# A change to a kernel

A Trainium2 kernel in raw Bass. Each change is traced through the code before it is run; then its result is given, and at the end why.

## The inputs

From the reference program:

~~~python
D_MODEL = 2048
BATCH = 1
SEQ = 256
DEPTH = 2
GLA_H = 4
GLA_DK = 64
GLA_DV = 128
GLA_GATE_RANK = 16
GLA_GATE_TAU = 16.0
GLA_CHUNK = 16
SSD_DINNER = 512
SSD_HD = 64
SSD_H = SSD_DINNER // SSD_HD
SSD_G = 2
SSD_N = 128
SSD_CONV = 4
SSD_CONV_DIM = SSD_DINNER + 2 * SSD_G * SSD_N
SSD_CHUNK = 64
MLA_H = 4
MLA_NOPE = 128
MLA_ROPE = 64
MLA_QK = MLA_NOPE + MLA_ROPE
MLA_V = 128
MLA_Q_LORA = 384
MLA_KV_LORA = 128
DIL_H = 4
DIL_HD = 128
DIL_CONFIGS = ((128, 1), (512, 4), (2048, 16))
DIL_MAX_W = 2048
Q_BLOCK = 128
ROPE_THETA = 10000.0
EPS = 1e-6
D_MIX = GLA_H * GLA_DV + SSD_DINNER + MLA_H * MLA_V + DIL_H * DIL_HD
IN_WIDTHS = (GLA_H * GLA_DV, SSD_DINNER, MLA_H * MLA_V, DIL_H * DIL_HD,
             GLA_H * GLA_DK, GLA_H * GLA_DK, GLA_H * GLA_DV, GLA_GATE_RANK,
             SSD_CONV_DIM, SSD_H,
             MLA_Q_LORA, MLA_KV_LORA, MLA_ROPE,
             DIL_H * DIL_HD, DIL_H * DIL_HD, DIL_H * DIL_HD)
N_IN = sum(IN_WIDTHS)
def setup_inputs(seed: int = 0) -> dict:
    key = jax.random.key(seed)
    ks = jax.random.split(key, 24)
    def nrm(k, shape, scale):
        return jax.random.normal(k, shape, jnp.float32) * scale
    def gain(k, n):
        return 1.0 + nrm(k, (DEPTH, n), 0.02)
    x = nrm(ks[0], (BATCH, SEQ, D_MODEL), 1.0)
    offs = jax.random.randint(ks[1], (BATCH, 1), 0, SEQ, dtype=jnp.int32)
    positions = offs + jnp.arange(SEQ, dtype=jnp.int32)[None, :]
    dt0 = jnp.exp(jax.random.uniform(ks[2], (DEPTH, SSD_H), jnp.float32, math.log(1e-3), math.log(1e-1)))
    return {
        'x': x,
        'positions': positions,
        'ln_g': gain(ks[3], D_MODEL),
        'w_in': nrm(ks[4], (DEPTH, D_MODEL, N_IN), D_MODEL ** -0.5),
        'w_out': nrm(ks[5], (DEPTH, D_MIX, D_MODEL), D_MIX ** -0.5),
        'gla_gate_w2': nrm(ks[6], (DEPTH, GLA_GATE_RANK, GLA_H * GLA_DK), GLA_GATE_RANK ** -0.5),
        'gla_gate_b': nrm(ks[7], (DEPTH, GLA_H * GLA_DK), 0.1),
        'gla_norm_g': gain(ks[8], GLA_DV),
        'ssd_conv_w': nrm(ks[9], (DEPTH, SSD_CONV, SSD_CONV_DIM), SSD_CONV ** -0.5),
        'ssd_conv_b': nrm(ks[10], (DEPTH, SSD_CONV_DIM), 0.02),
        'ssd_dt_bias': dt0 + jnp.log(-jnp.expm1(-dt0)),
        'ssd_A_log': jnp.log(jax.random.uniform(ks[11], (DEPTH, SSD_H), jnp.float32, 1.0, 16.0)),
        'ssd_D': 1.0 + nrm(ks[12], (DEPTH, SSD_H), 0.1),
        'ssd_norm_g': gain(ks[13], SSD_DINNER),
        'mla_q_norm_g': gain(ks[14], MLA_Q_LORA),
        'mla_kv_norm_g': gain(ks[15], MLA_KV_LORA),
        'mla_w_uq': nrm(ks[16], (DEPTH, MLA_Q_LORA, MLA_H * MLA_QK), MLA_Q_LORA ** -0.5),
        'mla_w_ukv': nrm(ks[17], (DEPTH, MLA_KV_LORA, MLA_H * (MLA_NOPE + MLA_V)), MLA_KV_LORA ** -0.5),
        'mla_q_head_g': gain(ks[18], MLA_QK),
        'mla_k_head_g': gain(ks[19], MLA_QK),
        'dil_q_g': gain(ks[20], DIL_HD),
        'dil_k_g': gain(ks[21], DIL_HD),
    }
def setup_inputs(seed=0):
    import zlib
    import numpy as np
    out = dict(_drawn_inputs(seed))
    spreads = {}
    factors = {'gla_gate_b': 3.525,
     'gla_norm_g': 7.82,
     'ssd_conv_b': 3.194,
     'ssd_norm_g': 4.186,
     'mla_q_norm_g': 8.0,
     'mla_kv_norm_g': 8.0,
     'mla_q_head_g': 8.0,
     'mla_k_head_g': 8.0,
     'dil_q_g': 8.0,
     'dil_k_g': 8.0}
    for name, (base, spread) in spreads.items():
        noise = np.random.default_rng([zlib.crc32(name.encode()), seed]).standard_normal(out[name].shape)
        drawn = base * np.exp(spread * noise) if base else spread * noise
        out[name] = jnp.asarray(drawn.astype(out[name].dtype))
    for name, factor in factors.items():
        out[name] = (out[name] * factor).astype(out[name].dtype)
    return out
~~~

## The kernel

This version passes the check below. Parts that the changes do not touch are left out, as marked.

~~~python
from contextlib import ExitStack
import numpy as np
import concourse.bass as bass
from concourse import mybir
ALU = mybir.AluOpType
ACT = mybir.ActivationFunctionType
AX = mybir.AxisListType
F32 = mybir.dt.float32
F32R = mybir.dt.float32r
U8 = mybir.dt.uint8
I32 = mybir.dt.int32
P = 128
S, D, DEPTH = 256, 2048, 2
T = S // P
# ... lines 15 to 42 left out
BLOCKS = [("u", N_GATE + c, WB) for c in (0, 1024, 1536, 2048, 512, 2560)]
# ... lines 44 to 60 left out
for _, _, _w in BLOCKS:
    for _ in range(UPB):
        UNIT_AT.append(UNIT_AT[-1] + P * UK * _w)
PROJ = [("q", k, MLA_H * MLA_QK) for k in range(MLA_QL // P)] + [("kv", MLA_QL // P, MLA_H * (MLA_NOPE + MLA_V))]
for _, _, _w in PROJ:
# ... lines 66 to 68 left out
for _n in range(UNITS):
    STREAM.append(_n)
    STREAM += [UNITS + j for j, (_which, _, _) in enumerate(PROJ) if _n == {"q": Q_AT, "kv": KV_AT}[_which]]
# ... lines 72 to 76 left out
PIECE_BASE = [sum(map(len, PIECES[:l])) for l in range(DEPTH + 1)]
# ... lines 78 to 88 left out
def tables():
# ... lines 90 to 97 left out
    taps = sum(((far >= 0) & (far <= w) & (far % d == 0)).astype(np.float32) for w, d in DIL_CONFIGS)
# ... lines 99 to 109 left out
def unit_order(w_in, w_out, w_uq, w_ukv):
    blocks = [
        (w_out if kind == "out" else w_in)[:, k0 * P:(k0 + UK) * P, c0:c0 + w]
        .reshape(DEPTH, UK, P, w).transpose(0, 2, 1, 3).reshape(DEPTH, -1)
        for kind, c0, w in BLOCKS for k0 in range(0, KT, UK)]
# ... lines 115 to 128 left out
PE_AT |= {"gla out": 45, "ssd cum": 50, "ssd gcol": 54, "ssd CB": 56,
          "ssd xs": 62, "mla cT": 64, "mla q 0": Q_AT, "mla q 1": Q_AT, "mla kv 0": KV_AT,
          "mla kv 1": KV_AT, "ssd Y": 76, "ssd yb": 81, "mla rT": 87, "mla S 0": 89, "mla PT 0": 92,
          "mla S 1": 93, "mla O 0": 94, "mla PT 1": 96, "mla O 1": 98, "dil S 0": 99,
          "dil PT 0": 102, "dil S 1": 103, "dil O 0": 104, "dil PT 1": 106, "dil O 1": 108,
          "yT 2": 110, "yT 3": 114}
LAST_READER = {"gla lr": ("act", "gla lr"), "gla z": ("dve", "gla la"),
               "gla level 0": ("act", "gla cross"), "gla out": ("dve", "gla o"),
               "ssd xs": ("dve", "ssd xdt"),
               "ssd cum": ("dve", "ssd row"), "ssd gcol": ("act", "ssd gcol"), "ssd CB": ("dve", "ssd CB"), "ssd Y": ("dve", "ssd yT"), "ssd yb": ("act", "ssd y"),
               "mla cT": ("dve", "mla cT"), "mla rT": ("act", "mla rT")}
LAST_READER |= {f"gla level {n}": ("dve", f"gla merge {n}") for n in range(1, 8)}
LAST_READER |= {f"mla {w} {t}": ("act", f"mla {w} {t}") for w in ("q", "kv") for t in range(2)}
for _m in ("mla", "dil"):
    for _i in range(2):
        LAST_READER |= {f"{_m} S {_i}": ("dve", f"{_m} max {_i}"), f"{_m} PT {_i}": ("act", f"{_m} PT {_i}"),
# ... lines 145 to 151 stand in the diff
X_LOAD = [6, 7, 8, 9]
X_STATS = [12, 13]
CONSTS_LOAD = 10
ROWS_LOAD = [60, 61, 62, 63]
PARAMS_LOAD = [20, 4]
ORDER = {
    "pe":
        "gla lr, gla z, gla level 0, gla level 1, gla level 2, gla level 3, gla level 4, gla level 5, "
        "gla level 6, gla level 7, gla out, ssd cum, ssd gcol, ssd CB, ssd xs, "
        "mla cT, ssd Y, ssd yb, mla rT, "
        "mla S 0, mla PT 0, mla S 1, mla O 0, mla PT 1, mla O 1, dil S 0, dil PT 0, dil S 1, dil O 0, "
        "dil PT 1, dil O 1, yT 2, yT 3",
    "act":
        "x rs sum, evac 0, evac 1, gla lr, gla abs, gla exp, gla ln, evac 2, gla E 0, gla E 1, "
        "gla E 2, gla cross, gla E 3, gla E 4, evac 3, gla E 5, gla E 6, gla E 7, evac 4, ssd abs, ssd exp, "
# ... lines 167 to 173 stand in the diff
        "gla W 2, gla merge 1, gla D 4, gla W 3, gla merge 2, gla D 5, gla W 4, gla merge 3, gla D 6, gla W 5, "
# ... lines 175 to 183 stand in the diff
        "x rs mean, x rs, gla rs mean, gla rs, mla crs mean, mla crs, mla rs 0 mean, mla rs 0, mla rs 1 mean, "
        "mla rs 1, dil rs 0 mean, dil rs 0, dil rs 1 mean, dil rs 1, ssd rs mean, ssd rs",
}
ORDER = {e: names.split(", ") for e, names in ORDER.items()}
def build(nc, xT_d, x_d, pos_d, cols_d, w_d, params_d, gla_w2, gla_b,
          consts_d, masks_d, out_d):
    ctx = ExitStack()
    with ctx:
        def sb(name, shape, dt=F32):
            return ctx.enter_context(nc.sbuf_tensor(name, shape, dt))
        def sem(name):
            return ctx.enter_context(nc.semaphore(name))
# ... lines 196 to 209 left out
        row_d = nc.dram_tensor("ssd_rows", (SSD_H, S), F32, kind="Internal").ap()
        posi = sb("posi", [P, T], I32)
        posf = sb("posf", [P, T])
        param, at = {}, 0
        param_rows = sb("param_rows", [P, sum(PARAM_WIDTHS.values())])
        for k, n in PARAM_WIDTHS.items():
            param[k] = param_rows[:, at:at + n]
            at += n
# ... lines 218 to 222 left out
        fold = sb("fold", [P, S * 4])
        st = sb("st", [P, 161])
        sth = sb("sth", [P, 64])
        ar = sb("arena", [P, 7704])
# ... lines 227 to 246 left out
        def A(start, size, pat=None, **k):
            v = ar[:, start:start + size]
            return v.rearrange(pat, **k) if pat else v
# ... lines 250 to 252 left out
        alrT = A(7192, S)
        qT = o[:, 2, 0, :].rearrange("p (a s) -> p a s", a=2)
        kT = o[:, 2, 1, :].rearrange("p (a s) -> p a s", a=2)
        acc = o[:, 3].rearrange("p r (t a q) -> p r t a q", t=T, a=2)
        GT = two(A(0, 512), 2)
        Dl = [A(512, 512), A(1024, 512)]
        Wl = [A(1536, 512), A(2048, 512)]
        Ql = [A(6168 + 512 * i, 512, "p (r t a s) -> p r t a s", r=2, t=T, a=2) for i in range(2)]
        cross = A(2560, 512, "p (r a q) -> p r a q", r=2, a=2)
        la = two(A(3072, 512), 2)
        lt = two(A(3584, 512), 2)
        xc = two(A(4096, 8 * (S + 3)), 8)
        xdt = two(A(4096, 1024), 2)
        CBm = two(A(256, 768), 2)
# ... lines 267 to 276 stand in the diff
            return u[:, f // 4, COL["xbc"] + (f % 4) * S:COL["xbc"] + (f % 4 + 1) * S]
        conv4 = [u[:, t, COL["xbc"]:COL["xbc"] + 4 * S] for t in range(2)]
        bsq = u[:, :, COL["cq"]:COL["cq"] + SSD_DI]
        def ssd_yT(f):
            return u[:, f // 2, COL["cq"] + f % 2 * S:COL["cq"] + (f % 2 + 1) * S]
        mqk = u[:, :, 0:8 * MLA_QK].rearrange("p t (h d) -> p t h d", h=8)
        mv = u[:, :, 1536:2048]
        msq = [A(c, MLA_QK) for c in (32, 1024, 1216, 5120, 5312, 5504, 5696, 5888)]
        mtmp = [A(i * 512, 512, "p (t h d) -> p t h d", t=T, h=8) for i in range(4)]
        mqT, mkT = two(A(0, 1024), 4), two(A(1024, 1024), 4)
        mrT = A(2048, 1024, "p (a b s) -> p a b s", a=2, b=2)
        mrr = A(2048, 1024, "p (t h d) -> p t h d", t=T, h=8)
        Pb, PT = two(A(4096, 768), 2), two(A(4864, 768), 2)
        gate = two(A(3072, 1024), 2)
        dqk = u[:, :, COL["dq"]:COL["dq"] + 1024].rearrange("p t (h d) -> p t h d", h=8)
        dv = u[:, :, COL["dv"]:COL["dv"] + 512]
        dsq = A(5632, 1024, "p (t h d) -> p t h d", t=T, h=4)
        dtmp = [A(5632 + i * 512, 512, "p (t h d) -> p t h d", t=T, h=4) for i in range(4)]
        dqT, dkT = two(A(5632, 1024), 4), two(A(6656, 1024), 4)
# ... lines 296 to 302 left out
        mx, nm, sm, ri = stat(124, 4), stat(128, 4), (stat(132, 4), stat(140, 4)), stat(136, 4)
        nv, dots = stat(144, 8), stat(153, 8)
        mss, mrs, dss, drs = (sth[:, 16 * i:16 * i + 16] for i in range(4))
        acc_ps = ctx.enter_context(nc.psum_tensor("gemm", [P, 2, T, WB], F32))
        pair = ctx.enter_context(nc.psum_tensor("pairs", [P, 2, 2, 512], F32))
        cols_in, small_in, consts_in, gate_in, params_in, out_written = (
            sem(k) for k in ("cols_in", "small_in", "consts_in", "gate_in", "params_in", "out_written"))
        XT_PARTS = ((0, 1), (1, 2), (2, 4), (4, 8), (8, 12), (12, 16))
        xT_in = [sem(f"xT_in_{c}") for c in range(len(XT_PARTS))]
# ... lines 312 to 318 stand in the diff
        x_turned, x_hi, x_lo = sem("x_turned"), sem("x_hi"), sem("x_lo")
        weights_in = [sem(f"weights_in_{i}") for i in range(RAW)]
        hi_done, split_done, unit_used = sem("hi_done"), sem("split_done"), sem("unit_used")
        stage = {e: sem(f"{e}_stages") for e in ORDER}
        setup = {e: sem(f"{e}_setup") for e in ORDER}
        seen = {e: [] for e in ORDER}
        def signal(e, name):
            assert ORDER[e][len(seen[e]) % len(ORDER[e])] == name, (e, name)
            seen[e].append(name)
            return stage[e], 1
        def reached(e, l):
            return lambda name: (stage[e], l * len(ORDER[e]) + ORDER[e].index(name) + 1)
# ... lines 331 to 344 left out
        OUT_PARTS = [(c * WB, (c + 1) * WB, 0, T) for c in range(D // WB - 1)]
        OUT_PARTS += [(D - WB, D, 0, 1), (D - WB, D - WB // 2, 1, 2), (D - WB // 2, D, 1, 2)]
        LAST_BY_ACT = len(OUT_PARTS) - 2
        def out_store(engine, i):
            c0, c1, t0, t1 = OUT_PARTS[i]
            engine.wait_ge(x_updated, updated(DEPTH - 1, 0) + i)
# ... lines 351 to 360 stand in the diff
                for g, n in enumerate(STREAM):
                    sp.wait_ge(split_done, l * PER_LAYER + g + 1)
                    if (l, n) == (0, 0):
                        sp.dma_start(raw[:, 0, WB:2 * WB], weights(l, n)[:, WB:2 * WB]).then_inc(weights_in[0], 16)
                    else:
                        sp.dma_start(raw[:, g % RAW, 0:unit_columns(n)], weights(l, n)).then_inc(weights_in[g % RAW], 16)
                    if (l, n) == (0, 0):
                        xT_load(sp, 1)
                    if l == 0 and n < len(XT_PARTS) - 2:
                        xT_load(sp, n + 2)
                    if (l, n) == (0, CONSTS_LOAD):
                        sp.dma_start(cst[:, 0:C_FR], consts_d[:, 0:C_FR]).then_inc(consts_in, 16)
                        sp.dma_start(lmask[:, :, :].rearrange("p a b -> p (a b)"), masks_d).then_inc(consts_in, 16)
                    if n in ROWS_LOAD:
# ... lines 375 to 384 stand in the diff
                        sp.dma_start(param_rows[:, :], params_d[l]).then_inc(params_in, 16)
                    if l == 0 and n in X_LOAD:
                        i = X_LOAD.index(n)
                        t, c = i // 2, slice(i % 2 * D // 2, (i % 2 + 1) * D // 2)
                        sp.dma_start(x[:, t, c], x_d.rearrange("o (t p) n -> p (o t) n", p=P)[:, t, c]).then_inc(x_in[i], 16)
            for i in range(len(OUT_PARTS)):
                if i != LAST_BY_ACT:
                    out_store(sp, i)
            sp.wait_ge(out_written, 16 * len(OUT_PARTS))
        @block.gpsimd
        def _(pool):
# ... lines 396 to 414 left out
            af, kf = angle[:, :], A(2048, 256)
            tf = A(2304, 256)
# ... lines 417 to 430 left out
            for l in range(DEPTH):
                me, act = reached("pool", l), reached("act", l)
                def rsqrt(name, dst, mean):
                    n = mean.shape[-1]
                    pool.wait_ge(*act(name + " sum"))
                    pool.tensor_tensor(nv[:, 0:n], mean, eps[:, 0:n], ALU.add).then_inc(*signal("pool", name + " mean"))
                    pool.wait_ge(*me(name + " mean"))
                    pool.tensor_tensor(dst, nv[:, 0:n], minus_half[:, 0:n], ALU.pow).then_inc(*signal("pool", name))
# ... lines 439 to 441 left out
                rsqrt("x rs", xrs, xss)
                rsqrt("gla rs", grs, gss)
                rsqrt("mla crs", crs, css)
                rsqrt("mla rs 0", mrs[:, 0:8], mss[:, 0:8])
                rsqrt("mla rs 1", mrs[:, 8:16], mss[:, 8:16])
                rsqrt("dil rs 0", drs[:, 0:8], dss[:, 0:8])
                rsqrt("dil rs 1", drs[:, 8:16], dss[:, 8:16])
                rsqrt("ssd rs", brs, bss)
                pool.wait_ge(*reached("dve", l)("yT 3"))
        @block.tensor
        def _(pe):
            pe.sem_inc(unit_used, SPLIT)
            pe.wait_ge(warm, 1)
            for i in range(WARM):
                pe.matmul(pair[:, 0, 0, :], A(0, P), A(0, WB), start=True, stop=True)
# ... lines 457 to 464 left out
            for l in range(DEPTH):
                me, act, dve = reached("pe", l), reached("act", l), reached("dve", l)
                def unit(g, n):
                    b, k0 = n // UPB, n % UPB * UK
                    w = BLOCKS[b][2]
                    if k0 == 0:
                        if b >= 2 and b - 2 in OUT_BLOCK:
                            pe.wait_ge(x_updated, updated(l, OUT_BLOCK[b - 2]))
                        elif b >= 2:
                            pe.wait_ge(*act(f"evac {b - 2}"))
                        elif l:
# ... lines 476 to 479 left out
                    if U_OUT <= n < U_OUT + UPB and n % 2 == 0:
                        pe.wait_ge(*dve(f"yT {(n - U_OUT) // 2}"))
# ... lines 482 to 534 left out
                def yT(j):
# ... lines 536 to 541 left out
                    last.then_inc(*signal("pe", f"yT {j}"))
                def gla_lr():
                    pe.wait_ge(*act("evac 1"))
# ... lines 545 to 556 left out
                def gla_level(n):
# ... lines 558 to 560 left out
                    for p in range(2):
# ... lines 562 to 565 left out
                        else:
                            for t in range(T):
                                to = ps[:, 0, :].rearrange("p (r t a s) -> p r t a s", r=2, t=T, a=2)[:, :, t, p, :]
                                last = pe.matmul(to, W[:, p, t * P:(t + 1) * P], Ql[n % 2][:, :, t, p, :], start=True, stop=True)
                    last.then_inc(*signal("pe", f"gla level {n}"))
                def gla_out():
                    pe.wait_ge(*dve("gla merge 7"))
                    pe.wait_ge(*act("gla cross"))
                    pe.wait_ge(*act("evac 4"))
# ... lines 575 to 622 left out
                def ssd_yb():
                    pe.wait_ge(*dve("ssd yT"))
# ... lines 625 to 638 left out
                def projection(g, j):
# ... lines 640 to 649 left out
                    for half, c, t in parts:
                        to = token_banks[t][:, half, 0:c.stop - c.start]
# ... lines 652 to 654 left out
                    for half, c, t in parts:
                        to = token_banks[t][:, half, 0:c.stop - c.start]
# ... lines 657 to 664 left out
                def scores(m, i, kq, rope):
                    pe.wait_ge(*act("mla rT" if rope else "dil kT"))
# ... lines 667 to 679 left out
                def probs_T(m, i):
# ... lines 681 to 685 left out
                    last.then_inc(*signal("pe", f"{m} PT {i}"))
                def values(m, i, v):
                    pe.wait_ge(*act(f"{m} PT {i}"))
# ... lines 689 to 695 left out
                    last.then_inc(*signal("pe", f"{m} O {i}"))
                def mla_rT():
                    pe.wait_ge(*dve("mla rope"))
# ... lines 699 to 703 left out
                def stages(n):
                    for name in PE_AT:
# ... lines 706 to 724 left out
                        elif name.startswith("dil O"):
# ... lines 726 to 745 left out
        def _(act_):
# ... lines 747 to 750 left out
            def xT_hi(i, l):
# ... lines 752 to 754 left out
                else:
                    if i < len(X_NEXT):
                        act_.wait_ge(*reached("dve", l - 1)(f"x turn {i}"))
# ... lines 758 to 760 left out
                for k in range(k0, k1):
                    part = xT0[:, k, :] if l == 0 else turned(i, k)
                    last = A_(a_hi[:, k, :], part, ACT.Copy, scale=gain(l, k))
                last.then_inc(x_hi, 1)
            for l in range(DEPTH):
                pe, me, dve, pool = reached("pe", l), reached("act", l), reached("dve", l), reached("pool", l)
                def hi(g, n):
                    c = unit_columns(n)
                    if (l, n) == (0, 0):
                        xT_hi(0, 0)
                        act_.wait_ge(first_in, 16)
                        A_(w_hi[:, 0, 0:WB], raw[:, 0, 0:WB], ACT.Copy).then_inc(first_hi, 1)
                        xT_hi(1, 0)
                        act_.wait_ge(weights_in[0], 16)
                        A_(w_hi[:, 0, WB:c], raw[:, 0, WB:c], ACT.Copy).then_inc(hi_done, 1)
# ... lines 776 to 778 left out
                    A_(w_hi[:, g % SPLIT, 0:c], raw[:, g % RAW, 0:c], ACT.Copy).then_inc(hi_done, 1)
                def x_stats(t):
# ... lines 781 to 786 left out
                    if t == T - 1:
                        square.then_inc(*signal("act", "x rs sum"))
                def yT(j):
                    act_.wait_ge(*(dve(f"y turn {j}") if j in Y_TURN else pe(f"yT {j}")))
                    act_.wait_ge(*used(l, (N_INB - 1) * UPB + 2 * j + 1))
                    A_(a_hi[:, 4 * j:4 * j + 4, :], y_columns(j), ACT.Copy).then_inc(*signal("act", f"yT {j}"))
                def evac(b):
                    kind, c0, w = BLOCKS[b]
                    act_.wait_ge(*used(l, (b + 1) * UPB - 1))
                    if b == 0:
                        act_.wait_ge(*pool("x rs"))
                        act_.wait_ge(*me("x rs sum"))
                    if kind == "u":
                        for t in range(T):
                            last = A_(u[:, t, c0 - N_GATE:c0 - N_GATE + w], acc_ps[:, b % 2, t, 0:w], ACT.Copy, scale=xrs[:, t:t + 1])
                    else:
                        g = GATE_ORDER.index(GATE_BLOCK[b])
                        act_.wait_ge(*(used(l, UNITS + len(PROJ) - 1) if g == 0 else dve(f"gated {GB}" if g == 1 else f"y {GATE_ORDER[g - 1]}")))
                        for t in range(T):
                            last = A_(gate[:, t, :], acc_ps[:, b % 2, t, :], ACT.Silu, scale=xrs[:, t:t + 1])
                    last.then_inc(*signal("act", f"evac {b}"))
                    if kind != "u":
                        act_.preload_act_table_set("natural_log_exp_and_others")
                def gla_lr():
                    act_.wait_ge(*pe("gla lr"))
                    act_.wait_ge(*dve("pad"))
                    A_(alrT[0:GLA_R, :], pair_of("gla lr")[0:GLA_R, 0, 0:S], ACT.Copy).then_inc(*signal("act", "gla lr"))
# ... lines 814 to 820 left out
                def gla_E(n):
                    B = P >> n
# ... lines 823 to 826 left out
                def gla_cross():
                    act_.wait_ge(*pe("gla level 0"))
                    A_(cross.rearrange("p r a q -> p r (a q)"), pair_of("gla level 0")[:, :, 0:256], ACT.Copy).then_inc(*signal("act", "gla cross"))
                def gla_norm():
# ... lines 831 to 833 left out
                    for t in range(T):
                        for h in range(GLA_H):
                            j = t * GLA_H + h
                            last = A_(A(512 + j * P, P), ps[:, t, h * P:(h + 1) * P], ACT.Square, scale=GLA_DV ** -0.5, accum_out=gss[:, j:j + 1])
                    last.then_inc(*signal("act", "gla rs sum"))
                def conv_tap3(i):
                    act_.wait_ge(*dve("ssd turn"))
# ... lines 841 to 858 left out
                def ssd_gcol():
                    act_.wait_ge(*pe("ssd gcol"))
                    A_(gcol, pair_of("ssd gcol")[:, 0, 0:16], ACT.Copy).then_inc(*signal("act", "ssd gcol"))
# ... lines 862 to 867 left out
                def ssd_sq():
                    act_.wait_ge(*dve(f"gated {GB}"))
# ... lines 870 to 873 left out
                    last.then_inc(*signal("act", "ssd rs sum"))
                def ssd_xD():
                    act_.wait_ge(*me("ssd silu 0"))
                    act_.wait_ge(*pe("mla cT"))
                    for f in range(SSD_DI // P):
                        last = A_(ssd_yT(f), conv(f), ACT.Copy, scale=skip(l, f))
                    last.then_inc(*signal("act", "ssd xD"))
                def ssd_y():
                    act_.wait_ge(*pe("ssd yb"))
                    A_(o[:, GB], pair_of("ssd yb"), ACT.Copy).then_inc(*signal("act", "ssd y"))
                def mla_c():
                    act_.wait_ge(*me("evac 5"))
                    for t in range(T):
                        A_(A(3072 + t * 512, MLA_QL), u[:, t, COL["cq"]:COL["cq"] + MLA_QL], ACT.Square, scale=MLA_QL ** -0.5, accum_out=css[:, t:t + 1])
                        last = A_(A(3072 + t * 512 + MLA_QL, MLA_KVL), u[:, t, COL["ckv"]:COL["ckv"] + MLA_KVL], ACT.Square, scale=MLA_KVL ** -0.5, accum_out=css[:, 2 + t:3 + t])
                    last.then_inc(*signal("act", "mla crs sum"))
                def mla_cT():
                    act_.wait_ge(*pe("mla cT"))
                    act_.wait_ge(*me("mla crs sum"))
                    A_(cT_hi[:, :, :], pair_of("mla cT").rearrange("p b (k s) -> p (b k) s", k=2), ACT.Copy).then_inc(*signal("act", "mla cT"))
                def mla_q(t):
                    act_.wait_ge(*used(l, UNITS + MLA_QL // P - 1))
                    A_(u[:, t, 0:768], pair_of(f"mla q {t}").rearrange("p b c -> p (b c)")[:, 0:768], ACT.Copy).then_inc(*signal("act", f"mla q {t}"))
                def mla_kv(t):
                    act_.wait_ge(*used(l, UNITS + len(PROJ) - 1))
                    ps = pair_of(f"mla kv {t}").rearrange("p b (h c) -> p (b h) c", h=2)
                    A_(mqk[:, t, 4:8, 0:P], ps[:, :, 0:P], ACT.Copy)
                    A_(mqk[:, t, 4:8, P:MLA_QK], u[:, t, COL["ckr"]:COL["ckr"] + 64].unsqueeze(1).to_broadcast([P, 4, 64]), ACT.Copy)
                    A_(mv[:, t, :].rearrange("p (h c) -> p h c", h=4), ps[:, :, P:2 * P], ACT.Copy).then_inc(*signal("act", f"mla kv {t}"))
                def head_sums(m, i):
# ... lines 904 to 906 left out
                    else:
                        act_.wait_ge(*me("dil rs 0 sum" if i else "mla rs 1 sum"))
# ... lines 909 to 911 left out
                        for h in range(4):
                            j = 8 * i + 4 * t + h
                            last = A_(sq[j % 8] if m == "mla" else sq[:, t, h, :], buf[:, t, 4 * i + h, :], ACT.Square, scale=buf.shape[-1] ** -0.5, accum_out=total[:, j:j + 1])
                    last.then_inc(*signal("act", f"{m} rs {i} sum"))
                def mla_rT():
# ... lines 917 to 925 stand in the diff
                        for t, (c0, c1) in enumerate(((0, P), (P, P + S))):
                            j = 2 * r + t
                            last = A_(Pb[:, r, c0:c1], Pb[:, r, c0:c1], ACT.Exp, bias=nm[:, j:j + 1], scale=SC[m],
                                      accum_out=sm[i][:, j:j + 1] if m == "mla" else None)
                    last.then_inc(*signal("act", f"{m} P {i}"))
                def probs_T(m, i):
                    act_.wait_ge(*pe(f"{m} PT {i}"))
                    A_(PT[:, :, :], pair_of(f"{m} PT {i}")[:, :, 0:384], ACT.Copy).then_inc(*signal("act", f"{m} PT {i}"))
                for place, n in enumerate(STREAM):
# ... lines 935 to 947 left out
                    for j in range(4):
                        if n == Y_SPLIT[j]:
                            yT(j)
                    if n in EVAC_AT:
                        evac(EVAC_AT[n])
# ... lines 953 to 1000 left out
                        head_sums("mla", 1)
                    if n == 80:
                        head_sums("dil", 0)
                    if n == 82:
                        head_sums("dil", 1)
# ... lines 1006 to 1012 stand in the diff
                    for m in ("mla", "dil"):
                        for i in range(2):
                            if n == slot(f"{m} S {i}"):
                                probs(m, i)
                            if n == slot(f"{m} PT {i}"):
# ... lines 1018 to 1024 left out
        def _(v):
            v.memset(A(0, WB), 0.0).then_inc(warm, 1)
# ... lines 1027 to 1035 left out
            def turn(to, rows, parts=range(4)):
                to = to.rearrange("p k (t i a) -> p t k i a", t=T, i=4)
                rows = rows.rearrange("p t (k f b) -> p t k f b", f=4, b=32)
                for i in parts:
                    for f in range(4):
                        last = v.transpose(to[32 * f:32 * f + 32, :, :, i, :], rows[32 * i:32 * i + 32, :, :, f, :])
                return last
            def turn_squares(to, rows):
                to = to.rearrange("p (f k t a) -> p t k f a", f=4, k=4, t=T)
                for t in range(T):
                    last = v.transpose(to[:, t], rows[:, t].rearrange("p k (f b) -> p k f b", f=4))
                return last
# ... lines 1048 to 1051 left out
            for l in range(DEPTH):
                pe, act, me, pool = reached("pe", l), reached("act", l), reached("dve", l), reached("pool", l)
                TT, TS, STT = v.tensor_tensor, v.tensor_scalar, v.scalar_tensor_tensor
                sig = lambda name: signal("dve", name)
                def pad():
                    v.memset(alrT, 1.0)
                    v.memset(xc[:, :, 0:3], 0.0).then_inc(*sig("pad"))
# ... lines 1059 to 1070 left out
                def yT(j):
                    v.wait_ge(*act(f"yT {j}"))
                    TT(a_lo[:, 4 * j:4 * j + 4, :], y_columns(j), a_hi[:, 4 * j:4 * j + 4, :].bitcast(F32), ALU.subtract).then_inc(*sig(f"yT {j}"))
                def gated(g):
                    b = [k for k in GATE_BLOCK if GATE_BLOCK[k] == g][0]
                    v.wait_ge(*act(f"evac {b}"))
                    v.wait_ge(*(act("ssd y") if g == GB else me({GA: "gla o", GC: "mla O 1", GD: "dil O 1"}[g])))
# ... lines 1078 to 1084 stand in the diff
                def gla_la():
                    v.wait_ge(setup["pool"], 3)
                    v.wait_ge(consts_in, 16 * 2)
                    v.wait_ge(*act("gla ln"))
                    STT(la, two(pair_of("gla z")[:, 0, :], 2), 0.0, lt, ALU.min, ALU.subtract).then_inc(*sig("gla la"))
                def gla_scan(p):
                    v.wait_ge(*me("gla la"))
                    v.tensor_tensor_scan(out=GT[:, p, :], data0=one_row(P), data1=la[:, p, :], initial=0.0, op0=ALU.mult,
                                         op1=ALU.add).then_inc(*sig(f"gla scan {p}"))
                def ssd_row():
                    v.wait_ge(*pe("ssd cum"))
                    v.tensor_tensor_scan(out=cum_row[0:SSD_H, :], data0=one_row(SSD_H), data1=pair_of("ssd cum")[0:SSD_H, 0, 0:S],
                                         initial=0.0, op0=ALU.mult, op1=ALU.add).then_inc(*sig("ssd row"))
                def gla_D(n):
                    B = P >> n
# ... lines 1100 to 1105 left out
                    TT(Dl[n % 2].rearrange("p (n s) -> p n s", s=2 * B), g, ref, ALU.subtract).then_inc(*sig(f"gla D {n}"))
                def gla_W(n):
                    B = P >> n
                    h = lambda t: t.rearrange("p (n s) -> p n s", s=2 * B)
                    W, E = h(Wl[n % 2]), h(Dl[n % 2])
                    k, q = h(kT.rearrange("p a s -> p (a s)")), h(qT.rearrange("p a s -> p (a s)"))
                    v.wait_ge(*act(f"gla E {n}"))
                    if n < 2:
                        v.wait_ge(*me("gla turn"))
# ... lines 1115 to 1120 left out
                    else:
                        for r in range(2):
                            rows = slice(64 * r, 64 * r + 64)
                            for p in range(2):
                                blocks = slice(p * (S // (2 * B)), (p + 1) * (S // (2 * B)))
                                to = Ql[n % 2][rows, r, :, p, :]
                                if B < 64:
                                    to = to.rearrange("p t (n s) -> p t n s", s=B)
# ... lines 1129 to 1131 left out
                                last = TT(to, qq, ee, ALU.mult)
                    last.then_inc(*sig(f"gla W {n}"))
                acc8 = acc.rearrange("p r t a q -> p (r t a) q")
                def gla_turn(i):
                    v.wait_ge(*act("evac 0"))
                    last = turn(o[:, 2].rearrange("p t c -> p (t c)").rearrange("p (k s) -> p k s", k=4), u[:, :, 0:WB], (i,))
                    if i == 3:
                        last.then_inc(*sig("gla turn"))
                def gla_dots():
                    v.wait_ge(*act("evac 0"))
                    for r in range(2):
                        for t in range(T):
                            for p in range(2):
                                h, j = 2 * p + r, (r * T + t) * 2 + p
                                q, key = (u[:, t, COL[c] + h * GLA_DK:COL[c] + (h + 1) * GLA_DK] for c in ("aq", "ak"))
                                last = v.tensor_tensor_reduce(out=A(512 + j * GLA_DK, GLA_DK), in0=q, in1=key, scale=GLA_DK ** -0.5, scalar=0.0,
                                                              op0=ALU.mult, op1=ALU.add, accum_out=dots[:, j:j + 1])
                    last.then_inc(*sig("gla dots"))
# ... lines 1150 to 1153 left out
                def gla_merge(n):
# ... lines 1155 to 1157 left out
                    B = P >> n
                    mask = lmask[:, n].unsqueeze(1).to_broadcast([P, 8, P])
                    to, mask = (k.rearrange("p c (n s) -> p c n s", s=2 * B)[:, :, :, B:] for k in (acc8, mask))
                    ps = pair_of(f"gla level {n}")[:, 0, :].rearrange("p (c n s) -> p c n s", c=8, s=B)
                    v.copy_predicated(to, mask, ps).then_inc(*sig(f"gla merge {n}"))
                def gla_norm():
                    v.wait_ge(*pool("gla rs"))
# ... lines 1165 to 1169 left out
                    last.then_inc(*sig("gla o"))
                def ssd_turn(i, j):
                    v.wait_ge(*act("evac 3"))
                    c = COL["xbc"] + i * WB
                    last = turn(xc[:, 4 * i:4 * i + 4, 3:3 + S], u[:, :, c:c + WB], (j,))
                    if (i, j) == (1, 3):
                        last.then_inc(*sig("ssd turn"))
                def ssd_dt0():
                    v.wait_ge(*act("evac 4"))
                    v.wait_ge(params_in, (l + 1) * 16)
                    TT(two(dtv, 2), u[:, :, COL["dt"]:COL["dt"] + 8], param["dtb"].unsqueeze(1).to_broadcast([P, 2, 8]), ALU.add).then_inc(*sig("ssd dt0"))
                def ssd_la():
                    v.wait_ge(*act("ssd ln"))
                    STT(dts, dtv, 0.0, dta, ALU.max, ALU.add).then_inc(*sig("ssd dt"))
                    v.wait_ge(*me("ssd dt"))
                    STT(two(las, 2), two(dts, 2), -1.0, eA.unsqueeze(1).to_broadcast([P, 2, 8]), ALU.mult, ALU.mult).then_inc(*sig("ssd la"))
                def conv_step(i, s):
# ... lines 1187 to 1193 left out
                    last.then_inc(*sig(f"conv {i} {s}"))
                def ssd_xdt():
                    v.wait_ge(*pe("ssd xs"))
                    ps = pair_of("ssd xs").rearrange("p t (h c) -> p t h c", h=8)
                    TT(xdt.rearrange("p t (h c) -> p (t h) c", h=8), ps.rearrange("p t h c -> p (t h) c"), dts.unsqueeze(2).to_broadcast([P, 16, 64]), ALU.mult).then_inc(*sig("ssd xdt"))
                def ssd_CB():
                    v.wait_ge(*pe("ssd CB"))
                    mk = cst[:, C_TRI:C_TRI + 384].unsqueeze(1).to_broadcast([P, 2, 384])
                    TT(CBm, pair_of("ssd CB")[:, :, 0:384], mk, ALU.mult).then_inc(*sig("ssd CB"))
                def ssd_E(g, h):
# ... lines 1204 to 1210 left out
                    if h == 3:
                        last.then_inc(*sig(f"ssd E {g}"))
                def ssd_M(g):
                    v.wait_ge(*act(f"ssd exp {g}"))
                    v.wait_ge(*me("ssd CB"))
                    TT(M[g][:, :, :], M[g][:, :, :], CBm[:, g, :].unsqueeze(1).to_broadcast([P, 4, 384]), ALU.mult).then_inc(*sig(f"ssd M {g}"))
                def ssd_add():
                    v.wait_ge(*pe("ssd Y"))
                    v.wait_ge(*act("ssd xD"))
                    TT(bsq, bsq, pair_of("ssd Y"), ALU.add).then_inc(*sig("ssd yT"))
                def ssd_norm():
                    v.wait_ge(*pool("ssd rs"))
# ... lines 1223 to 1226 left out
                    last.then_inc(*sig(f"y {GB}"))
                def mla_cn(t):
# ... lines 1229 to 1232 left out
                    if t:
                        last.then_inc(*sig("mla cn"))
                def mla_cT():
                    v.wait_ge(*act("mla cT"))
                    TT(cT_lo[:, :, :], pair_of("mla cT").rearrange("p b (k s) -> p (b k) s", k=2), cT_hi[:, :, :].bitcast(F32), ALU.subtract).then_inc(*sig("mla cT"))
                def head_norm(m, i, t):
                    v.wait_ge(*pool(f"{m} rs {i}"))
                    buf, rs = (mqk, mrs) if m == "mla" else (dqk, drs)
                    g = param[("q_hg", "k_hg")[i] if m == "mla" else ("dq_g", "dk_g")[i]]
                    for h in range(4):
                        j = 8 * i + 4 * t + h
                        last = STT(buf[:, t, 4 * i + h, :], buf[:, t, 4 * i + h, :], rs[:, j:j + 1], g, ALU.mult, ALU.mult)
# ... lines 1245 to 1261 stand in the diff
                    TT(tmp[1], x2, s, ALU.mult)
                    TT(tmp[2], x2, c, ALU.mult)
                    TT(tmp[3], x1, s, ALU.mult).then_inc(*sig(name + " products"))
                def rope_sums(name, y1, y2, tmp):
                    v.wait_ge(*me(name + " products"))
                    TT(y1, tmp[0], tmp[1], ALU.subtract)
                    TT(y2, tmp[2], tmp[3], ALU.add).then_inc(*sig(name))
                def smax(m, i):
                    v.wait_ge(*pe(f"{m} S {i}"))
                    if i:
                        v.wait_ge(*pe(f"{m} PT {i - 1}"))
# ... lines 1273 to 1280 left out
                    last.then_inc(*sig(f"{m} max {i}"))
                    v.wait_ge(*me(f"{m} max {i}"))
                    TS(nm, mx, -SC[m], None, ALU.mult).then_inc(*sig(f"{m} nmax {i}"))
                def taps(i):
# ... lines 1285 to 1290 left out
                    last.then_inc(*sig(f"dil P {i}"))
                def out_heads(m, i):
# ... lines 1293 to 1296 left out
                    if (m, i) != ("mla", 0):
                        v.wait_ge(*me(f"{m} O 0" if i else "mla O 1"))
                    v.reciprocal(ri, sm[i]).then_inc(*sig(f"{m} ri {i}"))
                    v.wait_ge(*me(f"{m} ri {i}"))
                    v.wait_ge(*pe(f"{m} O {i}"))
                    ps = pair_of(f"{m} O {i}")
                    g = GC if m == "mla" else GD
                    for t in range(T):
                        for r in range(2):
                            h, j = 2 * i + r, 2 * r + t
                            last = TS(o[:, g, t, h * P:(h + 1) * P], ps[:, t, r * P:(r + 1) * P], ri[:, j:j + 1], None, ALU.mult)
                    last.then_inc(*sig(f"{m} O {i}"))
                for place, n in enumerate(STREAM):
# ... lines 1310 to 1318 left out
                    for j in range(4):
                        if n == Y_SPLIT[j]:
                            yT(j)
# ... lines 1322 to 1336 left out
                    for i in range(2):
                        if n == 21 + i:
                            v.memset(Wl[i], 0.0)
                            v.memset(Ql[i].rearrange("p r t a s -> p (r t a s)"), 0.0).then_inc(*sig(f"gla zero {i}"))
# ... lines 1341 to 1382 left out
                        mla_cT()
                    if n == slot("ssd Y"):
                        ssd_add()
                    for t in range(T):
                        if n == 77 + t:
                            head_norm("mla", 0, t)
# ... lines 1389 to 1395 stand in the diff
                    if n == 84:
                        rope_sums("mla rope", mrr[:, :, :, 0:32], mrr[:, :, :, 32:64], mtmp)
                    for i in range(2):
                        b = dqk[:, :, 4 * i:4 * i + 4]
                        if n == 86 + i:
                            for t in range(T):
                                head_norm("dil", i, t)
                        if n == 88 + 2 * i:
                            rope_products(f"dil rope {i}", "dil rope 0" if i else "dil n 1 1", b[:, :, :, 0:64], b[:, :, :, 64:128], dtmp, 4, 64, 1)
                        if n == 89 + 2 * i:
                            rope_sums(f"dil rope {i}", b[:, :, :, 0:64], b[:, :, :, 64:128], dtmp)
                    for m in ("mla", "dil"):
                        for i in range(2):
# ... lines 1409 to 1412 left out
                            if n == slot(f"{m} O {i}"):
                                out_heads(m, i)
                    if l + 1 < DEPTH and n in X_NEXT:
                        j = X_NEXT[n]
                        v.wait_ge(x_updated, updated(l, j))
                        turn(xturned[j], x[:, :, j * WB:(j + 1) * WB]).then_inc(*sig(f"x turn {j}"))
                    if n == 93:
                        gated(GB)
                    if n == 96:
                        ssd_norm()
                    if n == 99:
                        gated(GA)
                    for j in Y_TURN:
                        if Y_TURN[j] <= n < Y_TURN[j] + 4:
                            y_turn(j, n - Y_TURN[j])
                    if n == 107:
                        gated(GC)
                    if n == 115:
                        gated(GD)
# ... lines 1432 to 1443 left out
def kernel(**inputs):
# ... lines 1445 to 1447 left out
    inputs = {n: np.asarray(a) for n, a in inputs.items()}
# ... lines 1449 to 1455 left out
    for name, a in given.items():
        arrays[f"in_{name}_dram"] = a
        args.append(nc.dram_tensor(f"in_{name}_dram", a.shape, mybir.dt.from_np(a.dtype), kind="ExternalInput").ap())
    for i, (shape, dtype) in enumerate(_OUTS):
        args.append(nc.dram_tensor(f"out_{i}_dram", shape, mybir.dt.from_np(np.dtype(dtype)), kind="ExternalOutput").ap())
# ... lines 1461 to 1463 left out
~~~

## The check

Each version is built for the chip and then run in the instruction-level simulator with its race detector on. The run must end, and the outputs must be finite and agree with the reference within bounds. A version can fail by a data race, a semaphore race, a deadlock, NaN or inf, wrong values, a read of memory that it has not written, or a refusal by the build. The simulator fills memory that was never written with NaN and refuses most reads of bytes that still belong to an earlier tile.

## Change 1, to the kernel above

~~~diff
--- before.py
+++ after.py
@@ -145,7 +145,7 @@
                         f"{_m} O {_i}": ("dve", f"{_m} O {_i}")}
 LAST_READER |= {f"yT {_j}": ("dve", f"yT {_j}") for _j in range(4)}
 JOBS = list(PE_AT)
-Y_TURN = {1: 98, 0: 102}
+Y_TURN = {1: 97, 0: 101}
 Y_SPLIT = [110, 112, 113, 117]
 X_NEXT = {UNITS - 21: 0, UNITS - 13: 1, UNITS - 5: 2}
 EVAC_AT = {(b + 1) * UPB + 2: b for b in range(1, N_INB)} | {14: 0}
@@ -167,7 +167,7 @@
         "ssd eA, ssd ln, conv 3 1, gla rs sum, conv 3 0, evac 5, ssd silu 1, "
         "mla crs sum, ssd gcol, evac 6, ssd silu 0, ssd exp 0, evac 7, mla cT, ssd xD, ssd exp 1, mla q 0, mla q 1, mla rs 0 sum, "
         "evac 8, mla kv 0, mla kv 1, mla rs 1 sum, dil rs 0 sum, evac 9, dil rs 1 sum, ssd y, mla qT, mla kT, evac 10, "
-        "mla rT, mla P 0, dil qT, ssd rs sum, mla PT 0, dil kT, mla P 1, evac 11, mla PT 1, dil P 0, dil PT 0, "
+        "mla rT, mla P 0, ssd rs sum, dil qT, mla PT 0, mla P 1, dil kT, evac 11, mla PT 1, dil P 0, dil PT 0, "
         "evac 12, dil P 1, dil PT 1, yT 0, yT 1, yT 2, evac 13, yT 3",
     "dve":
         "pad, gla turn, gla dots, gla zero 0, gla zero 1, gla la, gla scan 0, gla scan 1, gla D 0, gla D 1, gla W 0, gla D 2, gla W 1, gla D 3, "
@@ -175,9 +175,9 @@
         "gla merge 4, gla D 7, gla W 6, gla merge 5, gla W 7, gla merge 6, ssd turn, gla merge 7, ssd dt0, ssd dt, "
         "ssd la, conv 1 0, conv 1 1, gla o, conv 1 2, conv 1 3, conv 1 4, conv 1 5, ssd row, conv 0 0, conv 0 1, conv 0 2, "
         "conv 0 3, conv 0 4, conv 0 5, ssd CB, mla cn, ssd E 0, ssd xdt, mla cT, ssd E 1, ssd M 0, ssd M 1, "
-        "mla n 0 0, mla n 0 1, ssd yT, mla q squares, mla n 1 0, mla n 1 1, mla rope products, mla rope, mla k squares, dil n 0 0, dil n 0 1, "
+        "mla n 0 0, mla n 0 1, ssd yT, mla q squares, mla n 1 0, mla n 1 1, mla k squares, mla rope products, mla rope, dil n 0 0, dil n 0 1, "
         "dil n 1 0, dil n 1 1, dil rope 0 products, dil rope 0, dil q squares, dil rope 1 products, dil rope 1, dil k squares, mla max 0, "
-        "mla nmax 0, gated 1, mla max 1, mla nmax 1, y 1, mla ri 0, mla O 0, y 0, mla ri 1, mla O 1, y turn 1, dil max 0, "
+        "mla nmax 0, gated 1, mla max 1, mla nmax 1, y 1, mla ri 0, mla O 0, y 0, y turn 1, mla ri 1, mla O 1, dil max 0, "
         "dil nmax 0, dil P 0, y turn 0, dil max 1, dil nmax 1, dil P 1, dil ri 0, dil O 0, y 2, yT 0, dil ri 1, dil O 1, yT 1, "
         "yT 2, y 3, yT 3, x turn 0, x turn 1, x turn 2",
     "pool":
@@ -267,10 +267,13 @@
         M = [two(A(a, 1536), 4) for a in (6168, 1536)]
         rows = o[:, 2:4].rearrange("p g t c -> p (g t c)").rearrange("p (h s) -> p h s", h=SSD_H)
         xturned = [u[:, 0, j * 1024:(j + 1) * 1024].rearrange("p (k s) -> p k s", k=4) for j in range(3)]
-        SQUARES = {"mla q": A(3072, 1024), "mla k": A(4096, 1024), "dil q": u[:, 0, 0:1024], "dil k": u[:, 1, 0:1024]}
-        FOLD = {"mla q": fold, "mla k": fold, "dil q": fold, "dil k": A(6656, 1024)}
-        HEADS_AT = {"mla q": (79, 84, 86), "mla k": (85, 90, 88), "dil q": (90, 95, 94), "dil k": (92, 97, 96)}
-        yturned = [u[:, t, 0:1024].rearrange("p (k s) -> p k s", k=4) for t in range(2)]
+        SQUARES = {}
+        SQUARES["mla q"] = fold[:, :], A(3072, 1024), 79
+        SQUARES["mla k"] = A(6656, 1024), u[:, 1, 0:1024], 83
+        SQUARES["dil q"] = fold[:, :], u[:, 0, 0:1024], 90
+        SQUARES["dil k"] = A(6656, 1024), u[:, 1, 0:1024], 92
+        HEADS_AT = {"mla q": 86, "mla k": 88, "dil q": 95, "dil k": 97}
+        yturned = [A(t * 1024, 1024, "p (k s) -> p k s", k=4) for t in range(2)]
         def y_columns(j):
             return yturned[j] if j in Y_TURN else pair_of(f"yT {j}").rearrange("p b (k s) -> p (b k) s", k=2)
         def conv(f):
@@ -312,7 +315,8 @@
         x_in = [sem(f"x_in_{c}") for c in range(4)]
         first_in, first_hi, first_lo, last_tile = sem("first_in"), sem("first_hi"), sem("first_lo"), sem("last_tile")
         warm = sem("warm")
-        squares_in = {name: sem(name.replace(" ", "_") + "_squares_in") for name in HEADS_AT}
+        squares_out_done, squares_in = ({name: sem(name.replace(" ", "_") + end) for name in SQUARES} for end in ("_squares_out", "_squares_in"))
+        squares_d = {name: nc.dram_tensor(name.replace(" ", "_") + "_squares", (P, 4 * S), F32, kind="Internal").ap() for name in SQUARES}
         setup_chain = sem("setup_chain")
         x_updated = sem("x_updated")
         row_out, row_in = sem("row_out"), [sem(f"row_in_{i}") for i in range(SSD_H // 2)]
@@ -351,10 +355,14 @@
             engine.dma_start(out_d.rearrange("o (t p) n -> p (o t) n", p=P)[:, t0:t1, c0:c1], x[:, t0:t1, c0:c1]).then_inc(out_written, 16)
         @block.sync
         def _(sp):
-            def across(to, source, arrived):
-                for i in range(4):
-                    for f in range(4):
-                        sp.dma_start(to[32 * f:32 * f + 32, i * S:(i + 1) * S], source[32 * i:32 * i + 32, f * S:(f + 1) * S]).then_inc(arrived, 16)
+            def squares_out(l, name):
+                sp.wait_ge(*reached("dve", l)(f"{name} squares"))
+                sp.dma_start(squares_d[name], SQUARES[name][0]).then_inc(squares_out_done[name], 16)
+            def squares_back(l, name):
+                sp.wait_ge(squares_out_done[name], 16 * (l + 1))
+                away, to = squares_d[name].rearrange("(i b) (f c) -> f b i c", b=32, f=4), SQUARES[name][1]
+                for f in range(4):
+                    sp.dma_start(to[32 * f:32 * f + 32].rearrange("b (i c) -> b i c", i=4), away[f]).then_inc(squares_in[name], 16)
             xT_load(sp, 0)
             sp.dma_start(raw[:, 0, 0:WB], weights(0, 0)[:, 0:WB]).then_inc(first_in, 16)
             for l in range(DEPTH):
@@ -375,10 +383,11 @@
                         i = ROWS_LOAD.index(n)
                         sp.wait_ge(row_out, 16 * (l + 1))
                         sp.dma_start(rows[:, 2 * i:2 * i + 2, :], row_d[2 * i:2 * i + 2, :].partition_broadcast(P)).then_inc(row_in[i], 16)
-                    for name in HEADS_AT:
-                        if n == HEADS_AT[name][1]:
-                            sp.wait_ge(*reached("dve", l)(f"{name} squares"))
-                            across(SQUARES[name], FOLD[name], squares_in[name])
+                    for name, (_, _, at) in SQUARES.items():
+                        if n == at + 5:
+                            squares_out(l, name)
+                        if n == at + 7:
+                            squares_back(l, name)
                     if n == PARAMS_LOAD[l]:
                         if l:
                             sp.wait_ge(*reached("dve", l - 1)(f"y {GB}"))
@@ -917,9 +926,9 @@
                     act_.wait_ge(*pe("mla rT"))
                     A_(mrT.rearrange("p a b s -> p (a b) s"), pair_of("mla rT").rearrange("p b (k s) -> p (b k) s", k=2), ACT.Copy).then_inc(*signal("act", "mla rT"))
                 def heads_T(name, dst):
-                    act_.wait_ge(squares_in[name], 16 * 16 * (l + 1))
+                    act_.wait_ge(squares_in[name], 16 * 4 * (l + 1))
                     act_.wait_ge(*dve("mla rope" if name[:3] == "mla" else "dil rope 1"))
-                    A_(dst.rearrange("p h (t i a) -> p i (h t) a", t=T, i=4), SQUARES[name].rearrange("p (i c a) -> p i c a", i=4, a=32), ACT.Copy).then_inc(*signal("act", name + "T"))
+                    A_(dst.rearrange("p h (t i a) -> p i (h t) a", t=T, i=4), SQUARES[name][1].rearrange("p (i c a) -> p i c a", i=4, a=32), ACT.Copy).then_inc(*signal("act", name + "T"))
                 def probs(m, i):
                     act_.wait_ge(*dve(f"{m} nmax {i}"))
                     for r in range(2):
@@ -1006,7 +1015,7 @@
                     if n == slot("ssd yb"):
                         ssd_y()
                     for name, to in (("mla q", mqT), ("mla k", mkT), ("dil q", dqT), ("dil k", dkT)):
-                        if n == HEADS_AT[name][2]:
+                        if n == HEADS_AT[name]:
                             heads_T(name, to)
                     if n == slot("mla rT"):
                         mla_rT()
@@ -1078,7 +1087,7 @@
                     TT(o[:, g], o[:, g], gate, ALU.mult).then_inc(*sig(f"gated {g}" if g == GB else f"y {g}"))
                 def y_turn(j, i):
                     v.wait_ge(*me(f"y {j}"))
-                    v.wait_ge(*act("dil kT"))
+                    v.wait_ge(*pe("mla S 1"))
                     last = turn(yturned[j], o[:, j], (i,))
                     if i == 3:
                         last.then_inc(*sig(f"y turn {j}"))
@@ -1245,17 +1254,17 @@
                     last.then_inc(*sig(f"{m} n {i} {t}"))
                 def head_squares(name):
                     m, i = name[:3], "qk".index(name[4])
-                    if name == "mla k":
-                        v.wait_ge(squares_in["mla q"], 16 * 16 * (l + 1))
-                    if name == "mla q" and l:
-                        v.wait_ge(squares_in["dil q"], 16 * 16 * l)
-                    if name == "dil q":
-                        v.wait_ge(squares_in["mla k"], 16 * 16 * (l + 1))
+                    if m == "dil":
+                        v.wait_ge(squares_out_done["mla " + name[4]], 16 * (l + 1))
+                    elif l:
+                        v.wait_ge(squares_out_done["dil " + name[4]], 16 * l)
                     v.wait_ge(*me(f"mla n {i} 1" if m == "mla" else f"dil rope {i}"))
                     heads = (mqk if m == "mla" else dqk)[:, :, 4 * i:4 * i + 4, 0:P]
-                    turn_squares(FOLD[name], heads).then_inc(*sig(f"{name} squares"))
+                    turn_squares(SQUARES[name][0], heads).then_inc(*sig(f"{name} squares"))
                 def rope_products(name, after, x1, x2, tmp, nh, hd, step):
                     v.wait_ge(setup["act"], 1)
+                    if name == "dil rope 0":
+                        v.wait_ge(squares_out_done["mla k"], 16 * (l + 1))
                     v.wait_ge(*me(after))
                     s, c = (sc[:, a, :, 0:64:step].unsqueeze(2).to_broadcast([P, T, nh, hd]) for a in range(2))
                     TT(tmp[0], x1, c, ALU.mult)
@@ -1389,7 +1398,7 @@
                         if n == 81 + t:
                             head_norm("mla", 1, t)
                     for name in HEADS_AT:
-                        if n == HEADS_AT[name][0]:
+                        if n == SQUARES[name][2]:
                             head_squares(name)
                     if n == 83:
                         rope_products("mla rope", "mla n 1 1", mqk[:, :, :, P:P + 32], mqk[:, :, :, P + 32:P + 64], mtmp, 8, 32, 2)
~~~

### Trace

1. Hunks in order.
 - `Y_TURN` goes from 98/102 to 97/101.
 - Act `ORDER`: `ssd rs sum` ahead of `dil qT`, `mla P 1` ahead of `dil kT`.
 - Dve `ORDER`: `mla k squares` ahead of the mla rope, `y turn 1` ahead of `mla ri 1`.
 - `SQUARES` becomes (source, destination, place). mla k goes from fold/A(4096) to A(6656,1024)/u[:,1,0:1024]. `yturned` moves from u to A(0,1024) and A(1024,1024).
 - Four new semaphores `*_squares_out` and four DRAM scratches `squares_d`.
 - `across` (16 DMAs) becomes `squares_out` (1 DMA at place+5) and `squares_back` (4 DMAs at place+7).
 - `heads_T` waits 64 per layer. Its places become 86, 88, 95, 97.
 - `y_turn` waits `pe("mla S 1")`, not `act("dil kT")`.
 - `head_squares` waits on the out-DMAs. `dil rope 0` products wait for mla k's out-DMA.

2. Does the new route move the same elements? Old: `to[32f+b, i*S+c] = source[32i+b, f*S+c]`. New: `"(i b) (f c) -> f b i c"` gives away[f][b,i,c] = squares_d[32i+b, 256f+c], stored at to[32f+b, 256i+c]. They match, with shapes [32,4,256] on both sides. Partitions come from dim 0 on the SBUF side.

3. Counts: four back DMAs of 16 make 64, and `heads_T` waits 16*4*(l+1), so 64 then 128. Out: 16 per layer, and `squares_back` waits 16*(l+1). Each wait is for the full total of everything issued. The DRAM read waits for the DRAM write's completion semaphore, which is what the Trainium skill on DMA requires between dependent DMAs.

4. Do the signal orders hold, given the assert in `signal`? Dve: 77, 78 norms, `ssd yT`, 79 q squares, 81, 82 norms, then at 83 the squares loop precedes `rope_products`, so k squares, rope products, and rope at 84. This matches.
 For y turn 1, the last part is at n=100. The old list put `mla O 1` before y turn 1 (old end 101) and `dil max 0` after it. With PE places 98 and 99 and a common lead, that fixes the lead at 3: `mla O 1` at 101, `dil max 0` at 102. So y turn 1 at 100 follows `y 0` (99) and precedes `mla ri 1`. y turn 0 ends at 104, before `dil max 1` at 106. `dil P 1` stands before `dil ri 0` (107), so taps sit at the score slot, and `dil P 0` is at 102. Good.

5. Act order: `mla P 0` 92, `dil qT` 95 ahead of `mla PT 0` (95, later in the iteration), `mla P 1` 96, `dil kT` 97, `evac 11` at 98. The place of `ssd rs sum` is in left-out lines; the old list puts it between 94 and 95, which is compatible with the new list.

6. mla k's source A(6656..7680). M[0] covers 6168..7704, read by PE's ssd Y. Dve passed `ssd_add`, which waits `pe("ssd Y")`, before k squares. `dsq` ends at 6656. `dtmp[2]` and `[3]` overlap it: the first writer is `dil rope 0` products, closed by `v.wait_ge(squares_out_done["mla k"], 16 * (l + 1))`. dil k squares follow `dil rope 1`, and `dkT` is written only after dil k's back DMAs, which follow its out DMA.

7. fold: dil q squares wait for mla q's out DMA, and next layer's mla q waits `squares_out_done["dil q"]` at 16*l. Both reuse edges exist.

8. mla k's destination u[:,1,0:1024] overlays `mqk` token tile 1, heads 0 to 5. k squares itself is done, by `squares_out`. But `mla rope products` now comes after k squares and reads columns 128:192 of those heads. Is the DMA back ordered behind that read? `squares_back` has no explicit rope wait. At n=90, SP has passed `sp.wait_ge(split_done, l * PER_LAYER + g + 1)`, so unit 90-RAW has been split, given that the semaphore is primed for RAW buffers. The split lines and RAW are left out. If the split is Vector work at the head of each iteration and RAW is 6 or less, unit 84 or later follows the rope products of iteration 83 in Vector's strict FIFO, and the semaphore then carries the order. The schedule's own lag of five units between squares and out DMA fits a RAW of that size, because a larger one would make SP stall there. This is not proved by a printed line.

9. dil k's destination is the same u[:,1,0:1024], read earlier by act's `mla kT` (place 88). The back DMA is at SP's n=99. The same gate means unit 99-RAW is split, which needs act's hi part of that unit, issued after place 88 for any RAW up to about 10. The margin here is wider. dil q's destination u[:,0,0:1024] holds `mqk` tile 0, whose Vector readers all precede dil q squares.

10. mla q's destination A(3072) is `gate` from evac 10, which follows `mla qT` on act. mla k no longer touches A(4096), so Pb and PT lose an overlap.

11. `yturned` over A(0..2048) replaces mqT and mkT. Their readers are the mla scores, and `v.wait_ge(*pe("mla S 1"))` covers both pairs, because TensorE completes matmuls in order. Dve already waited for this at `mla max 1`, so no new blocking arises. Until yT 0 and 1 at 110 and 112, the printed maps put gate (3072), Pb/PT (4096 up) and dqT/dkT (5632 up) elsewhere. The next layer's first writers there are Vector's, after `evac 0` and after dve yT.

12. Deadlock? Act stalls at 95 for dil q's back DMA, issued by SP at n=97, which needs unit 97-RAW split. Act has handled 95, so RAW of 2 suffices. The same gap of two holds for 88/90 and 97/99. mla q is 86/86. Dve at 88 waits for SP's n=88 out DMA, whose gate is an earlier unit. No cycle.

13. DRAM scratch in layer 1: the write follows layer-1 squares. Layer 0's back DMAs were awaited by `heads_T`, and later act stages order dve after that. The four extra semaphores are few, though the total is not printed.

14. Forecast: the added waits cover each printed reuse, and values and orders agree. The riskiest access is mla k's DMA back into u[:,1] against the rope products' read. It is closed by SP's `split_done` gate at n=90, if RAW is as small as the lags suggest; otherwise a data race would come first. A pass is the likelier result.

Verdict before the run: it passes the check (chance of passing: 75 in 100).

### Result

The version passed the check. It also gave the right result on a Trainium2 chip.

## Why change 1 passed

A near version failed with a data race:

~~~text
RaceCondition: Single-core race (core 0)
WRITE(arena) without proper synchronization with prior op READ(arena) that updates mla_k_squares_out to 16, but this WRITE only waited on mla_k_squares_out >= 0. The prior op is SDMA packets on HWDGE queue of SP (qSPDynamicHW) engines 0,1,2,3,4,5,6,7,8,9,10,11,12,13,14,15 (#116 on engine 0).
Prior Instruction I-268 :  SP DMACopy wait:S[dve_stages]>=64 out=[dt.float32@mla_k_squares_set:[[1024, 128], [1, 1024]]] in=[dt.float32@arena_set+6656:[[7704, 128], [1, 1024]]] queue=qSPDynamicHW mode=Copy oob_is_err=True cce_op=AluOpType.bypass single_packet=False ant_dge_precooked=True  update:S[mla_k_squares_out]+=16
[cut]
~~~

From that version to this one:

~~~diff
--- before.py
+++ after.py
@@ -1264,4 +1264,6 @@
                 def rope_products(name, after, x1, x2, tmp, nh, hd, step):
                     v.wait_ge(setup["act"], 1)
+                    if name == "dil rope 0":
+                        v.wait_ge(squares_out_done["mla k"], 16 * (l + 1))
                     v.wait_ge(*me(after))
                     s, c = (sc[:, a, :, 0:64:step].unsqueeze(2).to_broadcast([P, T, nh, hd]) for a in range(2))
~~~

The easiest place to break is arena columns 6656 to 7680. `SQUARES["mla k"] = A(6656, 1024)` is the source of the DMA that copies the mla k squares to DRAM. `dtmp[2]` and `dtmp[3]`, at 6656 and 7168 with 512 columns each, cover exactly those columns. The `dil rope 0` products write them on Vector at place 88, and Sync issues the copy at 83 + 5 = 88.

The line that keeps this right is `v.wait_ge(squares_out_done["mla k"], 16 * (l + 1))`, under `if name == "dil rope 0":`. The near version lacks only those two lines. Its message names the reader, I-268: an SP DMACopy from `arena_set+6656` that waits for `dve_stages` 64, which is `mla k squares` in layer 0, and raises `mla_k_squares_out` to 16. The write "only waited on mla_k_squares_out >= 0". The message as printed does not name the writer; the lines that differ make it likely the rope products' write to `dtmp[2]` or `dtmp[3]`.

The rule: Vector's own order does not show that a DMA has finished reading; the wait for its full increment does. The message, read with the lines that differ, shows the first half, and the Trainium skill on DMA states that only the full 16 means all data has landed.

The trace in hindsight. The forecast was right. Step 6 decided it: it found the overlap of `dtmp` with the mla k source and quoted the line that closes it, the one whose absence the near run reports. Recounted: `dtmp[2]` and `dtmp[3]` span 6656 to 7680, M[0] ends at 7704, and four DMAs of 16 make 64. 

Step 14 ranked the access of step 8 as riskiest, the DMA back into `u[:,1]` against the rope products' read, and closed it only "if RAW is as small as the lags suggest". That rested on left-out lines, as did RAW in steps 9 and 12. Step 4's lead of 3 was inferred from the two order lists. The pass settles these doubts for the checker.

To carry over. When a DMA takes its source from a scratch region that a later stage reuses, find the first writer of those columns after the DMA is issued, and check that its engine waits for that DMA's full completion count in the layer that issued it, directly or through something that was issued after such a wait.
